# A change to a kernel

A Trainium2 kernel in raw Bass. Each change is traced through the code before it is run; then its result is given, and at the end why.

## The inputs

From the reference program:

~~~python
D_MODEL = 2048
BATCH = 1
SEQ = 256
DEPTH = 1
HEAD_DIM = 64
N_MIXERS = 4
GROUP_WIDTH = D_MODEL // N_MIXERS
N_HEADS = GROUP_WIDTH // HEAD_DIM
NSA_KV_HEADS = 2
NSA_GQA = N_HEADS // NSA_KV_HEADS
CMP_LEN = 32
CMP_STRIDE = 16
SLC_LEN = 64
SLC_TOP = 16
WINDOW = 512
FORCE_BONUS = 1.0e3
N_BUCKETS = 32
MAX_DISTANCE = 1024
CONV_W = 3
CHUNK = 128
Q_BLOCK = 128
D_FF = -(-8 * D_MODEL // (3 * 256)) * 256
NEG_INF = -1.0e30
A_Q_COLS = N_HEADS * HEAD_DIM
A_KV_COLS = 6 * NSA_KV_HEADS * HEAD_DIM
A_GATE_COLS = 3 * N_HEADS
B_COLS = 3 * GROUP_WIDTH
C_COLS = 2 * GROUP_WIDTH
D_COLS = 3 * GROUP_WIDTH
SPLIT_POINTS = (A_Q_COLS, A_Q_COLS + A_KV_COLS, A_Q_COLS + A_KV_COLS + A_GATE_COLS, A_Q_COLS + A_KV_COLS + A_GATE_COLS + B_COLS, A_Q_COLS + A_KV_COLS + A_GATE_COLS + B_COLS + C_COLS)
W_IN_COLS = SPLIT_POINTS[-1] + D_COLS
CHUNK_2 = 64
D_PLE = 256
EPS = 1e-6
POOL_WIDTH = D_MODEL // 2
POOL_WINDOWS = (2, 4, 8, 16)
POOL_GROUPS = len(POOL_WINDOWS)
def setup_inputs(seed=0):
    out = dict(first_inputs(seed))
    for name, value in second_inputs(seed + 1).items():
        if name != "x":
            out[name + "_2"] = value
    return out
def setup_inputs(seed=0):
    import zlib
    import numpy as np
    out = dict(_drawn_inputs(seed))
    spreads = {}
    factors = {'q_gain': 3.347,
     'k_gain': 3.217,
     'mix_norm_gain_2': 3.833,
     'q_lat_gain_2': 8.0,
     'kv_lat_gain_2': 7.998,
     'q_norm_gain_2': 8.0,
     'k_norm_gain_2': 8.0,
     'ffn_norm_gain_2': 17.016,
     'ple_norm_gain_2': 64.0}
    for name, (base, spread) in spreads.items():
        noise = np.random.default_rng([zlib.crc32(name.encode()), seed]).standard_normal(out[name].shape)
        drawn = base * np.exp(spread * noise) if base else spread * noise
        out[name] = __import__('jax').numpy.asarray(drawn.astype(out[name].dtype))
    for name, factor in factors.items():
        out[name] = (out[name] * factor).astype(out[name].dtype)
    return out
~~~

## The kernel

This version passes the check below. Parts that the changes do not touch are left out, as marked.

~~~python
import concourse.bass as bass
from concourse import mybir
from contextlib import ExitStack
import math
import numpy as np
F32 = mybir.dt.float32
F32R = mybir.dt.float32r
I32 = mybir.dt.int32
U32 = mybir.dt.uint32
ALU = mybir.AluOpType
ACT = mybir.ActivationFunctionType
AX = mybir.AxisListType
P = 128
T = 256
NT = T // P
D = 2048
KD = D // P
BANK = 512
HD = 64
NH = 8
# ... lines 21 to 29 left out
CMP_LEN, CMP_STRIDE = 32, 16
N_CMP = (T - CMP_LEN) // CMP_STRIDE + 1
N_CMP0 = (P - CMP_LEN) // CMP_STRIDE + 1
NEG = -1.0e30
# ... lines 34 to 38 left out
TOPK = 16
NKEYS = 128
SLOTS = NH * TOPK
HALF = 32
PQ_TILES = 2 * NH
# ... lines 44 to 46 left out
G_ROWS = 124
# ... lines 48 to 61 left out
class Chain:
    def __init__(self, nc, name):
        self.sem, self.n, self.eng = nc.alloc_semaphore(name), 0, None
    def on(self, eng):
        self.eng = eng
        return self
# ... lines 68 to 72 left out
    def __init__(self, source, view, rounds, last=4):
        self.source, self.view, self.rounds, self.last = source, view, rounds, last
class Ring:
    SLOTS = 4
    PIECE = 2048
    def __init__(self, nc):
        self.nc = nc
        self.buf = nc.alloc_sbuf_tensor("weights", [P, self.SLOTS, self.PIECE], F32)
        self.ready = [nc.alloc_semaphore(f"weights_ready{j}") for j in range(self.SLOTS)]
# ... lines 82 to 85 left out
        self.base = [0] * self.SLOTS
# ... lines 87 to 97 left out
    def fill(self, sp, stream, i, j, fills, wait=True, halves=(0, 1)):
        k = stream.view[0] // 2
        for half in halves:
            if wait:
                sp.wait_ge(self.lo_ready, i * 8 + (2 * (fills + j) + half - 3))
            sp.dma_start(self.raw(j, half, stream), stream.source(i, j)[:, half * k:half * k + k])\
                .then_inc(self.ready[(2 * j + half) % self.SLOTS], 16)
# ... lines 105 to 128 left out
    def split_hi(self, act, stream, i, j, half, skip=0):
        slot = (2 * j + half) % self.SLOTS
        act.wait_ge(self.ready[slot], i * 32 + (self.base[slot] + 16 * (j // 2 + 1)))
# ... lines 132 to 137 left out
        for part, (k, n) in enumerate(self.parts_of(stream)):
# ... lines 139 to 150 left out
        self.fills, self.base = state[0], list(state[1])
    def close(self, stream):
        for slot in range(self.SLOTS):
            self.base[slot] += 8 * (4 * (stream.rounds - 1) + stream.last)
        self.fills += 4 * stream.rounds
def wide(w, width, halves=2):
# ... lines 157 to 163 stand in the diff
        self.X = sb("residual", [P, NT, D], F32)
        self.XN = sb("normed", [P, NT, D], F32)
        self.squared = self.XN
        self.ident = sb("identity", [P, P], F32)
        self.gT = sb("gains", [P, G_ROWS], F32)
        self.ring = Ring(nc)
        self.psum = ps("banks", [P, 8 * BANK], F32)
        self.bank_free = [Signal(nc, f"product_bank_free{t}") for t in range(NT)]
        self.turned = Signal(nc, "transposes_done")
# ... lines 173 to 176 left out
        self.pool_chain, self.sp_chain = Chain(nc, "pool_chain"), Chain(nc, "loads")
# ... lines 178 to 180 left out
        self.rstd = sb("rstd", [P, 36], F32)
        self.att = sb("attention_statistics", [P, 4, NT, NH], F32)
    def bank(self, b, n=BANK, off=0):
        return self.psum[:, b * BANK + off:b * BANK + off + n]
# ... lines 185 to 189 left out
        ch = self.pool_chain.on(pool)
        st, rs = self.stat[:, at:at + count], self.rstd[:, at:at + count]
        ch(pool.tensor_scalar(st, st, 1.0 / n, eps, ALU.mult, ALU.add))
        ch(pool.tensor_tensor(out=rs, in0=st, in1=self.minus_half[:, 0:count], op=ALU.pow))
        if extra != 1.0:
            ch(pool.tensor_scalar(rs, rs, extra, 0.0, ALU.mult, ALU.add))
    def turn(self, jobs, pe, act, dve, start=None):
        tr, rd = self.turned, self.turned_read
        for j, (ins, dst, gains) in enumerate(jobs):
# ... lines 199 to 215 left out
            rows = dst.shape[0]
# ... lines 217 to 220 left out
            for n, gain in parts:
                src, to = self.psum[0:rows, b * BANK + off:b * BANK + off + n], flat[:, off:off + n]
# ... lines 223 to 235 left out
    def gain(self, row, scale_rows=P):
# ... lines 237 to 255 left out
    def features(self, ctx, kc):
        self.scopes += 1
        return [ctx.enter_context(self.nc.sbuf_tensor(f"features_{n}{self.scopes}", [P, kc, T], F32R)) for n in ("hi", "lo")]
    def turn_split(self, src, hT, gains, pe, act, dve, part=None):
# ... lines 260 to 313 left out
    def linear(self, stream, following, hT, src, gains, width, evac, on, norm=None, meanwhile=None, turned=None, begin=None, under=None):
        ring, kc = self.ring, len(gains)
        per = 2 if kc == KD else 4
# ... lines 317 to 434 left out
    def setup(self, first):
# ... lines 436 to 448 left out
        quarter = [slice(0, 4), slice(4, 8), slice(8, KD)]
        with self.block() as block:
# ... lines 451 to 460 left out
            def _(pool):
                ch = self.pool_chain.on(pool)
                ch(pool.memset(self.ident[:, :], 0.0))
                ch(pool.affine_select(out=self.ident[:, :], in_=self.ident[:, :], pattern=[[-1, P]],
                                      compare_op=ALU.not_equal, fill=1.0, base=0, channel_multiplier=1))
# ... lines 466 to 499 left out
        def gpsimd(pool):
# ... lines 501 to 503 left out
            pool.affine_select(out=self.tri[:, :], in_=self.ones[:, :], pattern=[[-1, P]],
                               compare_op=ALU.is_ge, fill=0.0, base=0, channel_multiplier=1)
        return {"sync": sync, "split": split, "squares": squares, "gpsimd": gpsimd}
    def rope_inputs(self, ctx):
        nc, a = self.nc, self.a
        tmp = lambda n, s, d=F32: ctx.enter_context(nc.sbuf_tensor(n, s, d))
        ang, turns, part = [self.XN[:, 1, 1024 + i * 4 * HALF:1024 + (i + 1) * 4 * HALF]
                            .rearrange("p (s t k) -> p s t k", s=2, t=NT) for i in range(3)]
# ... lines 512 to 565 left out
        ch = self.pool_chain.on(pool)
# ... lines 567 to 572 left out
        last = pool.memset(vec[:, T:2 * T], NEG)
# ... lines 574 to 586 left out
    def nsa_under(self, ctx, PR, startup, width, sticks):
        nc, a = self.nc, self.a
        tmp = lambda n, s: ctx.enter_context(nc.sbuf_tensor(n, s, F32))
# ... lines 590 to 596 left out
        S = flat[:, 0:NH * 3 * P]
# ... lines 598 to 618 left out
        scored, shifted, weighed, turned, kept, mixed, out_read = [self.sem("nsa_" + n) for n in (
            "scores", "maxima", "weights", "weights_turned", "weights_kept", "outputs", "outputs_read")]
        conv_gated, moved, sgu_loaded = self.sem("conv_gated"), self.sem("conv_moved"), self.sem("sgu_loaded")
# ... lines 622 to 625 left out
        ST = 4
        stat, rstd = self.stat[:, ST:ST + 26], self.rstd[:, ST:ST + 26]
# ... lines 628 to 637 left out
        rows = lambda h: slice(HD * (h % 2), HD * (h % 2) + HD)
# ... lines 639 to 983 left out
    def ffn(self, streams, following):
        nc, ring = self.nc, self.ring
        up, down = streams
        rounds = up.rounds
        with ExitStack() as ctx:
# ... lines 989 to 991 left out
            with ExitStack() as c2:
# ... lines 993 to 999 left out
                zeros = c2.enter_context(nc.sbuf_tensor("gate_zeros", [P, self.ZEROED * (T - self.ROWS)], F32))
# ... lines 1001 to 1162 left out
    def pool_bands(self, pool, band):
        ch = self.pool_chain.on(pool)
# ... lines 1165 to 1177 left out
        for g, w, lo, n in parts:
            v = band[:, g, lo:lo + n]
            last = pool.affine_select(out=v, in_=v, pattern=[[-1, n]], compare_op=ALU.is_ge, fill=0.0,
                                      base=w - 1, channel_multiplier=1)
# ... lines 1182 to 1186 left out
    def mla(self, stream, following, Z, KV, F):
        nc, a, ring = self.nc, self.a, self.ring
# ... lines 1189 to 1203 left out
        sems = lambda *names: [self.sem("mla_" + n) for n in names]
# ... lines 1205 to 1210 left out
        base = ring.fills
# ... lines 1212 to 1245 left out
        with ExitStack() as ctx:
            tmp = lambda n, s: ctx.enter_context(nc.sbuf_tensor(n, s, F32))
# ... lines 1248 to 1260 left out
            wturned, wkept, mixed, mread, pooled, pread, f_turned, f_hi, f_lo = sems(
# ... lines 1262 to 1270 left out
            BANKS = (4, 5, 6, 7, 4, 5, 6, 7, 5, 6, 7, 3)
# ... lines 1272 to 1305 left out
            with self.block() as block:
# ... lines 1307 to 1533 left out
                def _(dve):
                    ch = self.dve_chain.on(dve)
                    def keep(i):
                        _, dst, g = job(i)
                        dve.wait_ge(turned, i + 1)
                        to, src = dst.rearrange("p a b -> p (a b)"), self.bank(BANKS[i])
                        (dve.tensor_copy(to, src) if g is None else dve.tensor_scalar(to, src, g, None, ALU.mult)).then_inc(kept_dve, 1)
# ... lines 1541 to 1552 left out
                    def outputs(t):
                        dve.wait_ge(weighed, t + 1)
                        ch(dve.reciprocal(inv[:, t, :], sums[:, t, :]))
                        dve.wait_ge(mixed, t + 1)
# ... lines 1557 to 1576 left out
                    for b in range(1, 8):
# ... lines 1578 to 1586 left out
                        if b == 3:
                            rope(dve, ch, rot[:, :, :], kg[:, :, :], None, 1)
                            dve.sem_inc(rotated, 1)
# ... lines 1590 to 1663 left out
    def peer(self, stream):
        nc, a, ring = self.nc, self.a, self.ring
        U0, V0, END = PQ_TILES, PQ_TILES + NKEYS, PQ_TILES + 2 * NKEYS
        STEPS = END + KD
# ... lines 1668 to 1677 stand in the diff
        ROWSUM, SPREAD = 4, 6
        SCORES_AT = 60
        DENSE = T - ROWS
        PAIRS, CHUNKS, SPANS, PLACES = NKEYS // 2, KD // 2, NKEYS // 8, 9
        SPLIT = [V0 - 2, V0 - 1] + [V0 + 1 + k for k in range(6)]
# ... lines 1683 to 1692 left out
        PARTS, HP = 4, 2
        JP = 2 * HP
        LOW = -3.0e38
        FULL = TOPK - TOPK // 4
        slots_of = lambda t: FULL if t == ROW_TILE else TOPK
        rows_d = a["expert_rows"]
        values_d = a["expert_v_2"][0]
        s_d = nc.dram_tensor("expert_scores", (P, NKEYS, DENSE), F32, kind="Internal").ap()
        g_rows, g_d, zeroed = self.g_rows, self.g_d, self.gates_zeroed
# ... lines 1702 to 1705 left out
        with ExitStack() as ctx:
            tmp = lambda n, s, d=F32: ctx.enter_context(nc.sbuf_tensor(n, s, d))
            F = tmp("peer_features", [P, KD, 2, T], F32R)
            ring.parts(ctx)
            scratch = tmp("peer_scratch", [P, 6144])
            qpT = scratch[:, 0:4096].rearrange("p (j t) -> p j t", j=PQ_TILES)
            skT = scratch[:, 4096:6144].rearrange("p (j n) -> p j n", j=PQ_TILES)
            s_in = [XN[:, 1 - b, 0:8 * DENSE].rearrange("p (e t) -> p e t", t=DENSE) for b in range(2)]
# ... lines 1714 to 1721 stand in the diff
                place = q % PLACES
                if place < 2:
                    return applied_first[:, place]
                return F_flat[:, (place - 2) * per_pair:(place - 1) * per_pair].rearrange("p (e h t) -> p e h t", e=2, h=2)
            spill = scratch[:, 4096:6144].rearrange("p (c t) -> p c t", t=T)
# ... lines 1727 to 1732 stand in the diff
            square = scratch[:, 0:4096].rearrange("p (k t) -> p k t", t=T)
            proj = XN[:, :, :].rearrange("p t c -> p (t c)").rearrange("p (k t) -> p k t", t=T)
# ... lines 1735 to 1739 left out
            vif = tmp("top_index_f", [P, JP, TOPK])
            cv, ci = tmp("pair_values", [P, HP, TOPK]), tmp("pair_index", [P, HP, TOPK], U32)
            cab, cf = tmp("pair_parts", [P, 2, HP, TOPK], U32), tmp("pair_parts_f", [P, 2, HP, TOPK])
            io, iof = eg[:, 0, :].bitcast(I32), tmp("count_f", [P, P])
            sm = tmp("gate_sums", [P, HP])
# ... lines 1745 to 1757 stand in the diff
            added, spilled, left = sems("experts_added", "sums_spilled", "sums_left")
# ... lines 1759 to 1763 left out
            gate_left, gate_curved, out_ready, stored = sems(
                "ple_gate_left", "ple_gate_curved", "ple_out_ready", "output_stored")
            gathered = [self.sem(f"peer_rows_gathered{b}") for b in range(BUFS)]
# ... lines 1767 to 1769 left out
            curved, weighed, halved, split, applied, projection_in = sems(
# ... lines 1771 to 1783 left out
            def retrieval(dve, ch):
# ... lines 1785 to 1791 left out
                def tail(q):
                    t, part = tile_of(q), part_of(q)
                    g = gates_of[:, t, part * HP * TOPK:(part + 1) * HP * TOPK].rearrange("p (h k) -> p h k", h=HP)
                    dve.wait_ge(exped, q + 1)
                    ch(dve.tensor_reduce(sm[:, :], g, AX.X, ALU.add))
# ... lines 1797 to 1812 stand in the diff
                    t, part = tile_of(q), part_of(q)
                    area = XN[:, t, part * BANK:(part + 1) * BANK]
                    slots = slice(part * HP * TOPK, (part + 1) * HP * TOPK)
# ... lines 1816 to 1842 left out
                    for half in range(2):
                        m = area.rearrange("p (h k a) -> p h k a", h=HP, k=TOPK)
                        m3 = area.rearrange("p (hk a) -> p hk a", a=TOPK)
                        ch(dve.tensor_tensor(m3, cf[:, half].rearrange("p h k -> p (h k)").unsqueeze(2)
                                             .to_broadcast([P, HP * TOPK, TOPK]),
                                             iof[:, 0:TOPK].unsqueeze(1).to_broadcast([P, HP * TOPK, TOPK]), ALU.is_equal))
                        ch(dve.tensor_tensor(m, m, vif[:, half:JP:2, :].unsqueeze(2)
                                             .to_broadcast([P, HP, TOPK, TOPK]), ALU.mult))
                        ch(dve.tensor_reduce(eg[:, half, slots], m3, AX.X, ALU.add))
# ... lines 1852 to 1868 stand in the diff
                    yield
                yield
                tail(NT * PARTS - 1)
                yield
            with self.block() as block:
                @block.sync
                def _(sp):
                    for f in range(2, FILLS):
# ... lines 1877 to 1883 left out
                        if f == SCORES_AT:
                            sp.wait_ge(chosen, NT * PARTS)
# ... lines 1886 to 1888 left out
                        if f in LOADS:
# ... lines 1890 to 1899 left out
                            sp.dma_start(g_in[g % 2], g_d[:, 8 * g:8 * g + 8, :]).then_inc(g_back[g % 2], 16)
                        if f == END // 2 + 2:
                            sp.wait_ge(split, NKEYS // 2)
# ... lines 1903 to 1908 left out
                def _(pool):
# ... lines 1910 to 1927 stand in the diff
                        if k == 0:
                            pool.wait_ge(chosen, NT * (h // HP) + (t - ROW_TILE) % NT + 1)
                            if h > 0:
                                pool.wait_ge(scattered[t], 16 * h * slots_of(t))
                        pool.indirect_dma_start(out=g_rows[:, :], in_=gates_of[:, t, slot:slot + 1], in_offset=None, compute_op=ALU.add,
                                                out_offset=bass.IndirectOffsetOnAxis(ap=cell_of[:, t, slot:slot + 1], axis=0))\
                            .then_inc(scattered[t], 16)
                    pool.wait_ge(zeroed, 16 * NKEYS // self.ZEROED)
# ... lines 1936 to 1947 stand in the diff
                    pool.wait_ge(*x_squared(KD // 2 + 3))
                    self.rstd_on_pool(pool, D, NT)
                    pool.sem_inc(self.rstd_ready.sem, 1)
                @block.tensor
                def _(pe):
# ... lines 1953 to 1995 left out
                    pe.wait_ge(scores_read, NT * PARTS)
                    for u in range(NKEYS):
                        n, (g, part, pair) = V0 + u, self.value_unit(u)
                        i, j, half = at(n)
                        span = 2 * g + part
                        if part == 0:
# ... lines 2002 to 2011 stand in the diff
                            if u == 0 and c < 3:
                                pe.wait_ge(tile_read, V0 - 2 + c)
# ... lines 2014 to 2016 left out
                            both = self.bank(c, 2 * T).rearrange("p (h t) -> p h t", h=2)[:, :, 0:DENSE]
# ... lines 2018 to 2058 left out
                def _(act):
                    ch = self.act_chain.on(act)
                    def feature_hi(j):
                        act.wait_ge(added, SPANS - 1 if j < 4 else SPANS + j - 4)
                        if j < 4:
                            act.wait_ge(ring.used, piece_done(V0 + 121 + j))
# ... lines 2065 to 2067 left out
                    def spill_sums(act, span):
# ... lines 2069 to 2071 left out
                        for c in range(CHUNKS):
                            if c < CHUNKS - 1:
                                act.wait_ge(applied, (CHUNKS - 1) * span + c + 1)
                            else:
                                act.wait_ge(ring.used, piece_done(V0 + 8 * span + 7))
# ... lines 2077 to 2080 left out
                    for s in range(END):
# ... lines 2082 to 2087 left out
                        if 0 <= s - 2 < V0:
# ... lines 2089 to 2091 left out
                            n = T if s - 2 < U0 else DENSE
                            act.activation(rest[:, s % 2, 0:n], self.bank((s - 2) % 3, n, n), ACT.Copy).then_inc(rest_kept, 1)
                        if s == 1:
# ... lines 2095 to 2106 stand in the diff
                            if q == 0:
                                self.rstd_wait(act)
                            act.wait_ge(scored, q + 1)
                            act.activation(XN[:, t, part * BANK:(part + 1) * BANK], self.bank(6 + q % 2), ACT.Copy,
                                           scale=self.rstd[:, t:t + 1]).then_inc(scores_read, 1)
                        q = (s - RET) // 8 - 1
                        if (s - RET) % 8 == 0 and 0 <= q < NT * PARTS:
                            t, part = tile_of(q), part_of(q)
                            act.wait_ge(shifted, q + 1)
                            g = gates_of[:, t, part * HP * TOPK:(part + 1) * HP * TOPK]
                            act.activation(g, g, ACT.Exp).then_inc(exped, 1)
# ... lines 2118 to 2129 stand in the diff
                            act.wait_ge(normed, g + 1)
                            act.activation(s_in[g % 2], s_in[g % 2], ACT.Gelu_apprx_tanh)\
                                .then_inc(curved, 1)
                        if s > V0 and (s - V0) % 8 == 0:
# ... lines 2134 to 2142 left out
                    def squares(j):
                        if j == 0:
                            act.wait_ge(weighed, NKEYS // 2)
# ... lines 2146 to 2166 left out
                def _(dve):
# ... lines 2168 to 2187 left out
                    def leave_sums(dve, span):
                        for c in range(CHUNKS):
                            dve.wait_ge(spilled, CHUNKS * span + c + 1)
                            dve.tensor_tensor(spill[:, c, 0:DENSE], self.bank(c, DENSE), spill[:, c, 0:DENSE], ALU.add).then_inc(left, 1)
                    def add_sums(dve, span):
                        pieces = [(4 * (span % 2), 4)] if span < SPANS - 1 else [(4 + j, 1) for j in range(4)]
                        n_tokens = T if span >= SPANS - 2 else DENSE
                        for j, n in pieces:
                            c = 2 * (j % 4)
                            dve.wait_ge(left, CHUNKS * span + c + 2 * n)
                            to = XT[:, j:j + n, :, 0:n_tokens]
# ... lines 2199 to 2202 left out
                    for s in range(END):
# ... lines 2204 to 2213 left out
                        if s == 3:
                            self.rstd_wait(dve)
                            for t in range(NT):
                                last = dve.tensor_scalar(S_flat[:, t * P:(t + 1) * P], self.ident[:, :], self.rstd[:, t:t + 1],
                                                         None, ALU.mult)
                            last.then_inc(diag, 1)
                        if 0 <= s - RET < 8 * NT * PARTS + 2:
# ... lines 2221 to 2246 stand in the diff
                            if g == 0:
                                dve.wait_ge(spread_read, 1)
                            dve.wait_ge(s_back[g % 2], 16 * (g // 2 + 1))
# ... lines 2250 to 2259 stand in the diff
                        if s > V0 + 8 and s == (V0 + 121 if s > V0 + 118 else s // 8 * 8 + 6):
                            add_sums(dve, (s - V0) // 8 - 1)
# ... lines 2262 to 2334 left out
    def scaled_to(self, dst, width):
        def evac(eng, t, c, ps):
            to, scale = dst[:, t, bass.ds(c * width, width)], self.rstd[:, t:t + 1]
# ... lines 2338 to 2344 left out
    def run(self):
# ... lines 2346 to 2348 left out
        gate, up, down = kview("w_ffn_gate"), kview("w_ffn_up"), kview("w_ffn_down")
        uq, ukv = kview("w_uq_2"), kview("w_ukv_2")
        WI, WI2, WQ = 450, 352, self.WQ
# ... lines 2352 to 2361 left out
        X, to = self.X, self.scaled_to
# ... lines 2363 to 2365 left out
        with ExitStack() as ctx:
            PR = ctx.enter_context(nc.sbuf_tensor("projections", [P, NT, W_IN_COLS], F32))
# ... lines 2368 to 2380 left out
            turned, under = sticks.rest(s_out, hT)
# ... lines 2382 to 2389 stand in the diff
            Z = ctx.enter_context(nc.sbuf_tensor("projections2", [P, NT, IN2_COLS], F32))
# ... lines 2391 to 2402 left out
class Sticks:
# ... lines 2404 to 2407 left out
    BANKS = (6, 7, 4, 5, 6, 7, 6, 7)
    def __init__(self, k, PR):
        self.k, self.PR = k, PR
        sem = lambda n: k.sem("stick_" + n)
        self.scored, self.negd, self.expd, self.logd, self.soft, self.tailed, self.weighed, self.exped, self.mixed = [sem(n) for n in (
# ... lines 2413 to 2415 left out
        self.gsq, self.grs, self.gdone = [k.sem("group_" + n) for n in ("squares", "rstd", "normed")]
# ... lines 2417 to 2422 left out
    def of(self, x, g):
# ... lines 2424 to 2428 left out
    def rstd(self, g, t):
# ... lines 2430 to 2445 left out
        return act.activation(junk, self.group(g, t) if src is None else src, ACT.Square, accum_out=self.stat(g, t))
# ... lines 2447 to 2450 left out
        return act.activation(self.group(g, 0), src, ACT.Copy, scale=self.rstd(g, 0))
    def scale_dve(self, dve, g, src):
        return dve.tensor_scalar(self.group(g, 1), src, self.rstd(g, 1), None, ALU.mult)
    def begin_act(self, act, n, left):
        k, S = self.k, self.SGU
# ... lines 2456 to 2469 left out
        if n == 47:
# ... lines 2471 to 2476 left out
            act.activation(self.of(self.L, 0), self.of(self.L, 0), ACT.Exp).then_inc(self.expd, 1)
    def begin_dve(self, dve, n):
        k, S = self.k, self.SGU
        ch = k.dve_chain.on(dve)
# ... lines 2481 to 2507 left out
    def begin_pool(self, pool):
        k = self.k
        pool.wait_ge(self.squared, 1)
        k.rstd_on_pool(pool, BANK, NT, eps=1e-5, at=self.SGU + 4)
        pool.sem_inc(self.rs, 1)
        pool.wait_ge(self.gsq, 2)
        k.rstd_on_pool(pool, BANK, 4, at=self.NORM)
        pool.sem_inc(self.grs, 1)
    def rest(self, stream, hT):
        k, PR, ring = self.k, self.PR, self.k.ring
        Z, L, C, v, junk, of, group = self.Z, self.L, self.C, self.v, self.junk, self.of, self.group
# ... lines 2519 to 2670 left out
        nothing = lambda sp: None
        return ({"tensor": tensor_first, "scalar": scalar_first, "vector": vector_first, "gpsimd": gpsimd,
                 "sync": nothing, "sync_end": nothing}, {"tensor": tensor, "act": scalar, "dve": vector})
def gain_table(v):
    rows = np.zeros((P, G_ROWS), np.float32)
    for name, row, k in (("norm_mix", G_MIX, 16), ("norm_ffn", G_FFN, 16), ("mix_norm_gain_2", G_MIX2, 16),
                         ("ffn_norm_gain_2", G_FFN2, 16), ("ple_norm_gain_2", G_PLE, 16), ("group_gain", G_GROUP, 16),
                         ("pool_scale_2", G_POOL, 8), ("q_lat_gain_2", G_QLAT, 4), ("kv_lat_gain_2", G_KVLAT, 4)):
        rows[:, row:row + k] = np.asarray(v[name])[0].reshape(k, P).T
    for name, row in (("q_gain", G_Q), ("k_gain", G_K)):
        for h in range(2):
            rows[HD * h:HD * h + HD, row] = np.asarray(v[name])[0]
    for name, row in (("q_norm_gain_2", G_QN), ("k_norm_gain_2", G_KN)):
# ... lines 2684 to 2703 left out
def kernel(**inputs):
# ... lines 2705 to 2717 left out
    args["expert_rows"] = nc.dram_tensor("in_expert_rows", (NKEYS * NKEYS, D), F32, kind="ExternalInput").ap()
# ... lines 2719 to 2722 left out
~~~

## The check

Each version is built for the chip and then run in the instruction-level simulator with its race detector on. The run must end, and the outputs must be finite and agree with the reference within bounds. A version can fail by a data race, a semaphore race, a deadlock, NaN or inf, wrong values, a read of memory that it has not written, or a refusal by the build. The simulator fills memory that was never written with NaN and refuses most reads of bytes that still belong to an earlier tile. The race detector takes semaphore waits and drains, with what follows from them, as order. Queue order serves between TensorE's matmuls and transposes, except in the row-tile case below; on another engine it does not order a compute instruction's write after an earlier compute instruction's read, whatever the distance. It also counts as data races, when nothing orders them, two engines on one PSUM bank and 32-partition quadrant, reads included; two matmuls from different row tiles of one tiling mode into one bank and quadrant; and two Pool instructions in which different Q7 cores both read or both write the same 16 partitions, the cores being counted from each operand's start partition. A wait on an engine's compute instruction covers its earlier compute instructions. Most reads of SBUF or PSUM bytes last written under another tensor's name are refused, padding included.

## Change 1, to the kernel above

~~~diff
--- before.py
+++ after.py
@@ -157,7 +157,7 @@
     v = w.rearrange("(k p) n -> p k n", p=P)
     return lambda i, j: v[:, 8 * (j % 2):8 * (j % 2) + 8, bass.ds((i * 2 + j // 2) * width, width)]
 class Kernel:
-    WQ, ROWS, ZEROED = 384, 32, 8
+    WQ, ROWS, ZEROED = 384, 42, 8
     def __init__(self, nc, a, out):
         self.nc, self.a, self.out = nc, a, out
         sb, ps = nc.alloc_sbuf_tensor, nc.alloc_psum_tensor
@@ -1668,10 +1668,13 @@
         FILLS = STEPS // 2
         ROW_TILE, RET = NT - 1, 10
         ROWS, BUFS = self.ROWS, 3
-        SUM = [*range(78, 142, 2)]
+        GROUPS = P // ROWS
+        RUNS, USED = -(-SLOTS // GROUPS), GROUPS * ROWS
+        MINE = slice(P - ROWS, P)
+        SUM = [76 + c * 21 // 10 for c in range(31)] + [V0 - 1 + 2 * c for c in range(12)]
         DOTS = SUM[-1] + 2
-        free = [s for s in range(V0 + 17, V0 + 118) if (s - V0) % 16 not in (0, 5, 6, 8, 10, 14)]
-        ADD = [free[k * len(free) // ROWS] for k in range(ROWS)]
+        free = [s for s in range(V0 + 27, V0 + 118) if (s - V0) % 16 not in (0, 5, 6, 8, 10, 14)]
+        ADD = [free[k * len(free) // RUNS] for k in range(RUNS)]
         SCORE = [RET + 8 * q - 4 for q in range(4 * NT)]
         tile_of, part_of = lambda q: (ROW_TILE + q) % NT, lambda q: q // NT
         BACK = [76 + 3 * j for j in range(KD // 2)]
@@ -1714,8 +1717,8 @@
             g_in = [scratch[:, b * 2048:b * 2048 + 8 * DENSE].rearrange("p (e t) -> p e t", t=DENSE) for b in range(2)]
             S = tmp("peer_scores", [P, 2, 2, DENSE])
             S_flat = S[:, :, :, :].rearrange("p a b t -> p (a b t)")
-            dots, row_gate = tmp("row_products", [P, 2, ROWS]), tmp("row_gates", [P, 2, ROWS])
-            row_rstd, sel = tmp("row_rstd", [P, 1]), tmp("row_groups", [P, ROWS])
+            dots, row_gate = tmp("row_products", [P, 2, RUNS])[0:USED], tmp("row_gates", [P, 2, RUNS])[0:USED]
+            row_rstd, sel = tmp("row_rstd", [P, 1])[0:USED], tmp("row_groups", [P, ROWS])
             applied_first = tmp("applied_parts", [P, 2, 2, 2, DENSE], F32R)
             F_flat, per_pair = F[:, :, :, :].rearrange("p k h t -> p (k h t)"), 4 * DENSE
             def parts_of_pair(q):
@@ -1727,6 +1730,7 @@
             eg = tmp("peer_choice", [P, 6, P])
             gates_of, cell_of = eg[:, 2:4, :], eg[:, 4:6, :].bitcast(U32)
             token, token_i = tmp("token_number", [P, NT]), tmp("token_number_i", [P, NT], I32)
+            by_key, past = tmp("cell_steps", [P, 2, NT]), tmp("cells_past_table", [P, 1])
             R = tmp("peer_rstd", [P, T])
             rest = tmp("peer_rest", [P, 2, T])
             XT = self.X[:, :, :].rearrange("p i (j t) -> p j i t", t=T)
@@ -1745,13 +1749,16 @@
             rows, xg = tmp("expert_rows", [P, BUFS, D]), tmp("row_tokens", [P, D])
             row_sum = xg
             att = self.att[:, :, :, :].rearrange("p a t h -> p (a t h)")
-            pick = att[:, 0:ROWS].bitcast(U32)
+            pick = att[:, 0:RUNS].bitcast(U32)
+            lists = [rows[:, 1, 256 * n:256 * n + GROUPS * RUNS] for n in range(4)]
+            picked, picked_turned = lists[0].bitcast(U32), lists[1].bitcast(U32)
             sems = lambda *names: [self.sem("peer_" + n) for n in names]
             rest_kept, keys_in, counted, tile_read, diag, spread, spread_read = sems(
                 "rest_kept", "keys_loaded", "counted", "tile_read", "rstd_diagonal", "rstd_spread", "rstd_kept")
             scored, scores_read, shifted, exped, chosen = sems(
                 "scored", "scores_read", "shifted", "exponentials", "chosen")
             scattered = sems("gates_scattered_first", "gates_scattered_second")
+            moved, row_scale = sems("row_lists_moved", "row_rstd_moved")
             listed, row_summed, row_scores, xg_made, row_tokens, normed = sems(
                 "rows_listed", "rows_summed", "row_scores", "row_tokens_scaled",
                 "row_tokens", "scores_normed")
@@ -1797,16 +1804,22 @@
                     ch(dve.reciprocal(sm[:, :], sm[:, :]))
                     ch(dve.tensor_tensor(g, g, sm[:, :].unsqueeze(2).to_broadcast([P, HP, TOPK]), ALU.mult))
                     if t == ROW_TILE:
-                        for quarter in range(4):
-                            row_gate_part = row_gate[quarter * ROWS:quarter * ROWS + ROWS, 0, part * 8:part * 8 + 8]
-                            k = part * HP * TOPK + quarter * 8
-                            last = dve.tensor_copy(row_gate_part, gates_of[P - ROWS:P, t, k:k + 8])
-                        ch(last)
+                        ch(dve.tensor_copy(lists[2][:, part * HP * TOPK:(part + 1) * HP * TOPK],
+                                           gates_of[:, t, part * HP * TOPK:(part + 1) * HP * TOPK]))
+                        if part == PARTS - 1:
+                            turned = lambda x: x.rearrange("p (q c) -> p c q", q=GROUPS)
+                            full = SLOTS // GROUPS * GROUPS
+                            for of, to in ((picked, picked_turned), (lists[2], lists[3])):
+                                dve.tensor_copy(turned(to)[:, 0:SLOTS // GROUPS, :],
+                                                of[:, 0:full].rearrange("p (c q) -> p c q", q=GROUPS))
+                                last = dve.tensor_copy(turned(to)[:, SLOTS // GROUPS, 0:SLOTS - full], of[:, full:SLOTS])
+                            ch(last)
+                            dve.sem_inc(listed, 1)
                         for quarter in range(3):
                             for of in (gates_of, cell_of):
                                 both = of[:, t, part * HP * TOPK:(part + 1) * HP * TOPK].rearrange("p (h k) -> p h k", h=HP)
-                                last = dve.tensor_copy(both[P - ROWS:P, :, 4 * quarter:4 * quarter + 4],
-                                                       both[ROWS * quarter:ROWS * quarter + ROWS, :, FULL:TOPK])
+                                last = dve.tensor_copy(both[P - 32:P, :, 4 * quarter:4 * quarter + 4],
+                                                       both[32 * quarter:32 * quarter + 32, :, FULL:TOPK])
                         ch(last)
                     dve.sem_inc(chosen, 1)
                 for q in range(NT * PARTS):
@@ -1852,17 +1865,13 @@
                         yield
                     if q == 0:
                         dve.wait_ge(counted, 2)
-                    ch(dve.tensor_scalar(vif[:, 0:2, :].rearrange("p h k -> p (h k)"), eg[:, 0, slots], float(DENSE), token[:, t:t + 1],
+                    ch(dve.tensor_scalar(vif[:, 0:2, :].rearrange("p h k -> p (h k)"), eg[:, 0, slots], by_key[:, 0, t:t + 1], token[:, t:t + 1],
                                          ALU.mult, ALU.add))
-                    ch(dve.scalar_tensor_tensor(out=cell_of[:, t, slots], in0=eg[:, 1, slots], scalar=float(NKEYS * DENSE),
+                    ch(dve.scalar_tensor_tensor(out=cell_of[:, t, slots], in0=eg[:, 1, slots], scalar=by_key[:, 1, t:t + 1],
                                                 in1=vif[:, 0:2, :].rearrange("p h k -> p (h k)"), op0=ALU.mult, op1=ALU.add))
                     if t == ROW_TILE:
-                        for quarter in range(4):
-                            k = slice(part * 32 + quarter * 8, part * 32 + quarter * 8 + 8)
-                            last = dve.scalar_tensor_tensor(out=pick[quarter * 32:quarter * 32 + 32, part * 8:part * 8 + 8],
-                                                            in0=eg[P - ROWS:P, 0, k], scalar=float(NKEYS), in1=eg[P - ROWS:P, 1, k],
-                                                            op0=ALU.mult, op1=ALU.add)
-                        last.then_inc(listed, 1)
+                        ch(dve.scalar_tensor_tensor(out=picked[:, slots], in0=eg[:, 0, slots], scalar=float(NKEYS), in1=eg[:, 1, slots],
+                                                    op0=ALU.mult, op1=ALU.add))
                     ch(dve.tensor_tensor(gates_of[:, t, slots].rearrange("p (h k) -> p h k", h=HP), cv[:, :, :],
                                          cv[:, :, 0:1].to_broadcast([P, HP, TOPK]), ALU.subtract))
                     dve.sem_inc(shifted, 1)
@@ -1910,18 +1919,30 @@
                     self.pool_chain.on(pool)(pool.iota(io, pattern=[[1, P]], base=0, channel_multiplier=0))
                     pool.sem_inc(counted, 1)
                     self.pool_chain.on(pool)(pool.iota(token_i[:, :], pattern=[[P, NT]], base=0, channel_multiplier=1))
-                    self.pool_chain.on(pool)(pool.tensor_copy(token[:, :], token_i[:, :]))
+                    ch = self.pool_chain.on(pool)
+                    pool.memset(by_key[:, 0, :], float(DENSE))
+                    pool.memset(by_key[:, 1, :], float(NKEYS * DENSE))
+                    pool.memset(past[:, :], float(P * NKEYS * DENSE - (NT - 1) * P))
+                    ch(pool.tensor_copy(token[:, :], token_i[:, :]))
+                    for n in range(2):
+                        step = by_key[:, n, ROW_TILE:ROW_TILE + 1]
+                        pool.affine_select(out=step, in_=step, pattern=[[0, 1]], compare_op=ALU.is_ge, fill=0.0,
+                                           base=P - ROWS - 1, channel_multiplier=-1)
+                    ch(pool.affine_select(out=past[:, :], in_=past[:, :], pattern=[[0, 1]], compare_op=ALU.is_ge, fill=0.0,
+                                          base=ROWS - P, channel_multiplier=1))
+                    ch(pool.tensor_tensor(out=token[:, ROW_TILE:ROW_TILE + 1], in0=token[:, ROW_TILE:ROW_TILE + 1], in1=past[:, :],
+                                          op=ALU.add))
                     pool.sem_inc(counted, 1)
                     self.rstd_of_tiles(pool, D)
                     def gather(c):
-                        if c % 8 == 0 and c < ROWS:
-                            pool.wait_ge(listed, c // 8 + 1)
+                        if c == 0:
+                            pool.wait_ge(moved, 16 * 2 * GROUPS)
                         if c >= BUFS:
                             pool.wait_ge(row_summed, 2 * (c - BUFS + 1))
                         else:
                             pool.wait_ge(xg_made, 1)
-                        pool.indirect_dma_start(out=rows[:, c % BUFS, :], out_offset=None, in_=rows_d if c < ROWS else values_d,
-                                                in_offset=bass.IndirectOffsetOnAxis(ap=pick[:, c % ROWS:c % ROWS + 1], axis=0))\
+                        pool.indirect_dma_start(out=rows[0:USED, c % BUFS, :], out_offset=None, in_=rows_d if c < RUNS else values_d,
+                                                in_offset=bass.IndirectOffsetOnAxis(ap=pick[0:USED, c % RUNS:c % RUNS + 1], axis=0))\
                             .then_inc(gathered[c % BUFS], 16)
                     def scatter(t, h, k):
                         slot = h * TOPK + k
@@ -1936,12 +1957,12 @@
                     row_heads, other_heads = [(ROW_TILE, h) for h in range(NH)], [(1 - ROW_TILE, h) for h in range(NH)]
                     heads = row_heads[:1] + [y for pair in zip(row_heads[1:], other_heads) for y in pair] + other_heads[-1:]
                     cells = [(t, h, k) for t, h in heads for k in range(slots_of(t))]
-                    early, mixed = 124, 4
-                    for n, cell in enumerate(cells[:early]):
+                    early, mixed = 116, 4
+                    for cell in cells[:early]:
                         scatter(*cell)
-                        if n < BUFS:
-                            gather(n)
-                    for c in range(BUFS, 2 * ROWS):
+                    for c in range(BUFS):
+                        gather(c)
+                    for c in range(BUFS, 2 * RUNS):
                         gather(c)
                         for cell in cells[early + mixed * (c - BUFS):early + mixed * (c - BUFS + 1)]:
                             scatter(*cell)
@@ -2002,10 +2023,10 @@
                             pe.wait_ge(split, 8 * g + pair + 1)
                         ring.wait(pe, i, j, half)
                         if g == NKEYS // 16 - 1 and pair == 6:
-                            pe.wait_ge(row_summed, 4 * ROWS)
+                            pe.wait_ge(row_summed, 4 * RUNS)
                             for c in range(CHUNKS):
                                 d = (CHUNKS * part + c) * P
-                                pe.matmul(self.bank(c, ROWS, T + DENSE), row_sum[:, d:d + P], sel[:, :], start=False, stop=False)
+                                pe.matmul(self.bank(c, ROWS, T + DENSE), row_sum[0:USED, d:d + P], sel[0:USED, :], start=False, stop=False)
                         wh, wl = [w[:, half, :].rearrange("p (e d) -> p e d", e=2) for w in (ring.hi, ring.lo)]
                         applied_pair = parts_of_pair(8 * g + pair)
                         for c in (range(CHUNKS) if u > 0 else [*range(3, CHUNKS), *range(3)]):
@@ -2095,12 +2116,21 @@
                             self.sum_squares(x, act, None)
                         if s == 5:
                             act.dma_start(rows[:, 0, :], a["ffn_norm_gain_2"].to_broadcast([P, D])).then_inc(row_tokens, 16)
-                            for quarter in range(4):
-                                act.dma_start(xg[quarter * ROWS:quarter * ROWS + ROWS, :], self.X[P - ROWS:P, NT - 1, :])\
+                            for q in range(GROUPS):
+                                act.dma_start(xg[q * ROWS:q * ROWS + ROWS, :], self.X[MINE, NT - 1, :])\
                                     .then_inc(row_tokens, 16)
                         if s == 6:
                             act.wait_ge(spread, 1)
                             act.activation(R[:, :], self.bank(3, T), ACT.Copy).then_inc(spread_read, 1)
+                        if s == 9:
+                            for q in range(GROUPS):
+                                act.dma_start(row_rstd[q * ROWS:q * ROWS + ROWS, :], self.rstd[MINE, NT - 1:NT]).then_inc(row_scale, 16)
+                        if s == RET + 60:
+                            act.wait_ge(listed, 1)
+                            for q in range(GROUPS):
+                                mine, to = slice(q * RUNS, (q + 1) * RUNS), slice(q * ROWS, (q + 1) * ROWS)
+                                act.dma_start(pick[to, :], picked_turned[MINE, mine]).then_inc(moved, 16)
+                                act.dma_start(row_gate[to, 0, :], lists[3][MINE, mine]).then_inc(moved, 16)
                         if s - 2 in SCORE:
                             q = SCORE.index(s - 2)
                             t, part = tile_of(q), part_of(q)
@@ -2118,12 +2148,13 @@
                         if s - 2 in BACK:
                             j = BACK.index(s - 2)
                             if j == 0:
-                                act.wait_ge(row_tokens, 80)
+                                act.wait_ge(row_tokens, 16 * (GROUPS + 1))
                                 act.wait_ge(self.squares.sem, self.squares.at(2))
                             act.wait_ge(*x_turned(j + 1))
                             act.activation(XT[:, j], self.bank(5).rearrange("p (i t) -> p i t", t=T), ACT.Copy).then_inc(self.turned_read["act"].sem, 1)
                         if s == DOTS + 1:
                             act.wait_ge(row_scores, 1)
+                            act.wait_ge(row_scale, 16 * GROUPS)
                             act.activation(row_gate[:, 1, :], row_gate[:, 1, :], ACT.Gelu_apprx_tanh,
                                            scale=row_rstd[:, 0:1]).then_inc(row_scores, 1)
                         for g in [g for g in range(NKEYS // 8) if CURVE[g] == s]:
@@ -2221,26 +2252,26 @@
                             next(choose)
                         if s == 8:
                             dve.wait_ge(spread, 1)
-                            for quarter in range(4):
-                                ch(dve.tensor_copy(row_rstd[quarter * 32:quarter * 32 + 32, :], self.rstd[P - ROWS:P, NT - 1:NT]))
-                            ch(dve.tensor_reduce(sel[:, :], self.ident[:, :].rearrange("p (q t) -> p t q", q=4), AX.X, ALU.add))
+                            ch(dve.tensor_reduce(sel[:, :], self.ident[:, 0:USED].rearrange("p (q t) -> p t q", q=GROUPS), AX.X, ALU.add))
                         if s == 10:
-                            dve.wait_ge(row_tokens, 80)
-                            ch(dve.tensor_tensor(xg[:, :], xg[:, :], rows[:, 0, :], ALU.mult))
+                            dve.wait_ge(row_tokens, 16 * (GROUPS + 1))
+                            ch(dve.tensor_tensor(xg[0:USED, :], xg[0:USED, :], rows[0:USED, 0, :], ALU.mult))
+                            for to in (lists[1], lists[3]):
+                                ch(dve.memset(to[:, GROUPS * RUNS - 1:GROUPS * RUNS], 0.0))
                             dve.sem_inc(xg_made, 1)
                         for c in [c for c, at_step in enumerate(SUM) if at_step == s]:
                             dve.wait_ge(gathered[c % BUFS], 16 * (c // BUFS + 1))
-                            row = rows[:, c % BUFS, :]
-                            dve.tensor_tensor_reduce(row, row, xg[:, :], 1.0, 0.0, ALU.mult, ALU.add, dots[:, 0, c:c + 1])\
+                            row = rows[0:USED, c % BUFS, :]
+                            dve.tensor_tensor_reduce(row, row, xg[0:USED, :], 1.0, 0.0, ALU.mult, ALU.add, dots[:, 0, c:c + 1])\
                                 .then_inc(row_summed, 2)
                         for c in [c for c, at_step in enumerate(ADD) if at_step == s]:
-                            dve.wait_ge(gathered[(ROWS + c) % BUFS], 16 * ((ROWS + c) // BUFS + 1))
-                            row, weight = rows[:, (ROWS + c) % BUFS, :], row_gate[:, 0, c:c + 1]
-                            dve.wait_ge(row_summed, 2 * (ROWS + c))
+                            dve.wait_ge(gathered[(RUNS + c) % BUFS], 16 * ((RUNS + c) // BUFS + 1))
+                            row, weight, to = rows[0:USED, (RUNS + c) % BUFS, :], row_gate[:, 0, c:c + 1], row_sum[0:USED, :]
+                            dve.wait_ge(row_summed, 2 * (RUNS + c))
                             if c == 0:
-                                last = dve.tensor_scalar(row_sum[:, :], row, weight, None, ALU.mult)
+                                last = dve.tensor_scalar(to, row, weight, None, ALU.mult)
                             else:
-                                last = dve.scalar_tensor_tensor(out=row_sum[:, :], in0=row, scalar=weight, in1=row_sum[:, :],
+                                last = dve.scalar_tensor_tensor(out=to, in0=row, scalar=weight, in1=to,
                                                                 op0=ALU.mult, op1=ALU.add)
                             last.then_inc(row_summed, 2)
                         for g in [g for g in range(NKEYS // 8) if CURVE[g] - 1 == s]:
@@ -2250,10 +2281,11 @@
                             dve.tensor_tensor(s_in[g % 2], s_in[g % 2], R[:, 0:DENSE].unsqueeze(1).to_broadcast([P, 8, DENSE]), ALU.mult)\
                                 .then_inc(normed, 1)
                         if s == DOTS:
-                            dve.wait_ge(row_summed, 2 * ROWS)
+                            dve.wait_ge(row_summed, 2 * RUNS)
                             dve.tensor_copy(row_gate[:, 1, :], dots[:, 0, :]).then_inc(row_scores, 1)
                         if s == DOTS + 2:
                             dve.wait_ge(row_scores, 2)
+                            dve.wait_ge(moved, 16 * 2 * GROUPS)
                             ch(dve.tensor_tensor(row_gate[:, 0, :], row_gate[:, 0, :], row_gate[:, 1, :], ALU.mult))
                         if s > V0 and (s - V0) % 8 == 0:
                             leave_sums(dve, (s - V0) // 8 - 1)
@@ -2382,8 +2414,8 @@
             self.linear(s_out, s_up, hT, None, self.gains_of(G_GROUP, KD), BANK, self.add_out, ("dve", "dve"), turned=turned, under=under)
             self.turn_split_close(range(KD))
         dense = T - self.ROWS
-        self.g_rows = nc.dram_tensor("expert_gates", (P * NKEYS * dense, 1), F32, kind="Internal").ap()
-        self.g_d = self.g_rows.rearrange("(p e t) o -> p e (t o)", e=NKEYS, t=dense)
+        self.g_rows = nc.dram_tensor("expert_gates", (P * NKEYS * dense + P, 1), F32, kind="Internal").ap()
+        self.g_d = self.g_rows[0:P * NKEYS * dense, :].rearrange("(p e t) o -> p e (t o)", e=NKEYS, t=dense)
         self.gates_zeroed = self.sem("expert_gates_zeroed")
         self.ffn((s_up, s_down), s_in2)
         with ExitStack() as ctx:
~~~

### Trace

1. Hunks in order.
 - `ROWS` 32 → 42, so `DENSE` = 256 − 42 = 214.
 - Constants: `GROUPS` = 128 // 42 = 3, `RUNS` = ceil(128/3) = 43, `USED` = 126, `MINE` = partitions 86..127; new `SUM`, `free`, `ADD`.
 - `dots`, `row_gate`, `row_rstd` are cut to 126 partitions; `sel` is [128, 42].
 - New tensors `by_key` and `past`; `lists` lies in `rows[:, 1]`; new semaphores `moved` and `row_scale`.
 - `tail`: transposed slot lists, and a fold with 32 written out.
 - `retrieval`: cell numbers use a per-partition `by_key`; picks go to `picked`.
 - Pool: builds `by_key` and `past`; gathers run on 126 partitions; the interleaving of scatters with gathers changes.
 - PE: the row matmul has K = 126, N = 42.
 - ACT: DMAs fill `xg`, `row_rstd`, `pick`, `row_gate`.
 - DVE: sums and adds over 126 partitions, new waits.
 - `g_rows` gets P elements past the table.

2. Schedule. `V0` = 16 + 128 = 144. `SUM` has 31 + 12 = 43 entries: 76, 78, 80, ..., c=30 gives 139, then 143, 145, ..., 165. `DOTS` = 167, the gate product is at 169, and `free` starts at 171. `free` runs to 260 with 10 of every 16 steps kept, so it holds more than 43 entries and `ADD` has no repeat. The last add is at or before 261 = V0 + 117, ahead of the PE wait `4 * RUNS` = 172 in group 7, pair 6. The increments are 43·2 + 43·2 = 172. The counts agree.

3. Shapes. `pick = att[:, 0:43]`, and `att` holds 4·2·8 = 64 columns. A list is 129 columns in a 256-column pitch. `8 * DENSE` = 1712, inside 2048. `parts_of_pair` uses 7·856 = 5992 of 8192. `bank(c, 42, 470)` ends at 512, exactly one bank, beside the dense columns 256..469. Tensors sized by `DENSE` shrink and the new and grown ones add a few hundred bytes, so space is no concern.

4. Is any operand at an odd start partition? `MINE` starts at 86 and destinations at 42 and 84, but those appear only in DMAs. DVE, ACT and PE operands start at 0, or, in the fold, at 96 against 0, 32 and 64. The fold pairs have a single tensor input each. K = 126 leaves the matmul over all four row groups. Legal.

5. Slot lists. `turned(to)[c, q]` is `to[q*43 + c]`. The first copy moves slots 0..125 to c = 0..41; the second moves 126 and 127 to c = 42, q = 0, 1. Entry 128 remains, and the s==10 memset of `to[:, 128:129]` writes it in lists 1 and 3. Its index is 0 and its gate is 0, so the gathered row adds nothing. `picked` is written for all four parts with `ch` before the last tail, and `lists[2]` likewise before its turn. Every byte read has a writer under the name `expert_rows`.

6. Do `lists` and the gathers collide in `rows[:, 1]`? DVE writes, `ch(last)` waits, then `dve.sem_inc(listed, 1)`. ACT at s = 70 waits `listed` ≥ 1 and issues six DMAs, +96 on `moved`. Pool waits `16 * 2 * GROUPS` = 96 in `gather(0)`, before `gather(1)`. A full count means all six landed. `lists[0]` and `lists[2]` are done by then too. Ordered.

7. Can ACT at step 70 deadlock? `tail(6)` is the row tile's part 3. ACT exponentiates q = 6 at RET + 56 = 66, before step 70. After the loop the generator yields once and then runs `tail(7)`, that is step RET + 65; the same offset would put `tail(6)` at RET + 57. The exact yields are in omitted lines, so this is likely rather than proved.

8. Row scale. At s = 9 ACT reads `self.rstd`; it passed `rstd_wait` at s = 8 (`SCORE[0]` = 6). Three DMAs give 48, and `row_scale` is waited at 48 before the gelu at 168. `row_tokens`: one gain DMA and three token DMAs = 64, as both waits say. `sel` takes 126 identity columns as 3 × 42, which gives one where p % 42 == t. Both rest on full counts.

9. Pool setup. Three memsets precede `ch(pool.tensor_copy(token...))`, whose wait covers them. The selects keep `by_key` for 85 − p ≥ 0 and `past` for p ≥ 86. The chained select covers both `by_key` selects, and `counted` rises afterwards. All operands start at partition 0. For p ≥ 86 of tile 1 the token becomes total + p, where total = 128·128·214 = 3,506,176; the cell is at most total + 127, inside the enlarged table and below 2^24. Other cells use tokens 0..213. In bounds.

10. The fold. Partitions 96..127 give up their own slots 0..11 to slots 12..15 of partitions 0..95. Row gates were copied to `lists[2]` first, and row indices come from `eg` directly. Partitions 86..95 still scatter, to the cells past the table. Real contributions of 0..85 all survive once.

11. Are the extra cells safe? The scatter is an accumulate. Tail elements total+86..total+95 are hit by partitions 86..95 on every slot, and in slots 8..11 again by folded copies in 118..127. Inside a head, successive slots have no wait; only `k == 0` waits `scattered`. The Trainium skill's DMA page warns that unordered accumulates on the same bytes lose additions. The value lost is never used: `g_d` is `self.g_rows[0:P*NKEYS*dense]` and the loads read only `g_d`. Whether a detector resolves these dynamic addresses is not shown. A conservative whole-table footprint would already have conflicted among one head's slots in the unchanged loop, but exact addresses would expose this new overlap. This stays a real risk of a data race.

12. Are those elements initialised? The zeroing count is `16 * NKEYS // ZEROED`, with zeros sized 8·214, which matches `g_d`; no printed line zeroes the tail. The accumulate therefore reads old tail bytes, and NaN may remain there. It cannot reach an output, for the reason in step 11. A strict read check on an accumulate destination would refuse it, so this is open as well.

13. Scatter supply. Cells: 8·12 + 8·16 = 224. Early 116 leaves 108, or 27 gathers of 4, c = 3..29. `gather(29)` waits for sum 26 at step 130, before V0. The early part reaches only row head 4 and other head 3, needing `chosen` ≤ 5, which DVE reaches without any gather. The placement of the loads of `g_d` is omitted; no cycle appears in printed lines. `gathered` counts cycle over 3 buffers, +16 each, and a reuse waits `row_summed` of the earlier owner.

14. Weighing. Counts, layout, ownership and live arithmetic close. The riskiest new access is the scatter beyond the table, repeated without order and onto unzeroed bytes; the slice `self.g_rows[0:P * NKEYS * dense, :]` keeps its values out of every result, but does not itself order them. If the checker follows those dynamic accumulates, a data race is the likeliest failure, with an unwritten read next. Since the results are unaffected and the rest is consistent, a pass is somewhat more likely than not.

Verdict before the run: it passes the check (chance of passing: 60 in 100).

### Result

The version failed with a data race.

~~~text
RaceCondition: Single-core race (core 0)
READ(expert_gates) without proper synchronization with prior op WRITE(expert_gates) that updates peer_gates_scattered_second to 16, but this READ only waited on peer_gates_scattered_second >= 0. Both are SDMA packets (numbered per (queue, engine) ring, over the whole run, in the order their producers registered them): prior is packet #34 on SWDGE queue 0 (qPoolDynamic) engine 13; current is packet #35 on SWDGE queue 0 (qPoolDynamic) engine 13: same ring (engine 13), but no packet from #34 up to (not including) #35 carries DMB, and a bit on the later packet itself orders nothing before it. Reme [cut]
Prior Instruction I-9755 :  PL DMACopy out=[dt.float32@expert_gates_set:[[1, 3506304], [1, 1]]] in=[dt.float32@peer_choice_set+384:[[768, 128], [1, 1]], dt.uint32@peer_choice_set+640:[[768, 128], [1, 1]], R[Pool_last_index_9753]] queue=qPoolDynamic mode=Copy oob_is_err=True cce_op=AluOpType.add single_packet=False ant_dge_precooked=False  update:S[peer_gates_scattered_second]+=16
Current Instruction I-9758 :  PL DMACopy out=[dt.float32@expert_gates_set:[[1, 3506304], [1, 1]]] in=[dt.float32@peer_choice_set+385:[[768, 128], [1, 1]], dt.uint32@peer_choice_set+641:[[768, 128], [1, 1]], R[Pool_last_index_9756]] queue=qPoolDynamic mode=Copy oob_is_err=True cce_op=AluOpType.add single_packet=False ant_dge_precooked=False  update:S[peer_gates_scattered_second]+=16
~~~

## Trying a fix

Step 11 found it. I-9755 and I-9758 scatter adjacent columns, 384 and 385 of `peer_choice`; engine 13's packet #35 reads `expert_gates` unordered after #34's write. Partitions 86..95 need a separate cell per slot, including folded ones. Step 12's unwritten tail also needs zeros.

~~~diff
--- before.py
+++ after.py
@@ -1731,5 +1731,6 @@
             gates_of, cell_of = eg[:, 2:4, :], eg[:, 4:6, :].bitcast(U32)
             token, token_i = tmp("token_number", [P, NT]), tmp("token_number_i", [P, NT], I32)
-            by_key, past = tmp("cell_steps", [P, 2, NT]), tmp("cells_past_table", [P, 1])
+            by_key, past = tmp("cell_steps", [P, 2, NT]), tmp("cells_past_table", [P, 2])
+            past_zeros = tmp("zeros_past_table", [P, TOPK])
             R = tmp("peer_rstd", [P, T])
             rest = tmp("peer_rest", [P, 2, T])
@@ -1759,5 +1760,5 @@
                 "scored", "scores_read", "shifted", "exponentials", "chosen")
             scattered = sems("gates_scattered_first", "gates_scattered_second")
-            moved, row_scale = sems("row_lists_moved", "row_rstd_moved")
+            moved, row_scale, past_zeroed = sems("row_lists_moved", "row_rstd_moved", "past_table_zeroed")
             listed, row_summed, row_scores, xg_made, row_tokens, normed = sems(
                 "rows_listed", "rows_summed", "row_scores", "row_tokens_scaled",
@@ -1868,4 +1869,7 @@
                     ch(dve.tensor_scalar(vif[:, 0:2, :].rearrange("p h k -> p (h k)"), eg[:, 0, slots], by_key[:, 0, t:t + 1], token[:, t:t + 1],
                                          ALU.mult, ALU.add))
+                    if t == ROW_TILE:
+                        ch(dve.scalar_tensor_tensor(out=vif[:, 0:2, :], in0=iof[:, 0:TOPK].unsqueeze(1).to_broadcast([P, 2, TOPK]),
+                                                    scalar=past[:, 1:2], in1=vif[:, 0:2, :], op0=ALU.mult, op1=ALU.add))
                     ch(dve.scalar_tensor_tensor(out=cell_of[:, t, slots], in0=eg[:, 1, slots], scalar=by_key[:, 1, t:t + 1],
                                                 in1=vif[:, 0:2, :].rearrange("p h k -> p (h k)"), op0=ALU.mult, op1=ALU.add))
@@ -1923,5 +1927,9 @@
                     pool.memset(by_key[:, 0, :], float(DENSE))
                     pool.memset(by_key[:, 1, :], float(NKEYS * DENSE))
-                    pool.memset(past[:, :], float(P * NKEYS * DENSE - (NT - 1) * P))
+                    pool.memset(past[:, 0:1], float(P * NKEYS * DENSE - (NT - 1) * P))
+                    pool.memset(past[:, 1:2], float(P))
+                    ch(pool.memset(past_zeros[:, :], 0.0))
+                    pool.dma_start(g_rows[P * NKEYS * DENSE:P * NKEYS * DENSE + P * TOPK, :].rearrange("(p k) o -> p (k o)", k=TOPK),
+                                   past_zeros[:, :]).then_inc(past_zeroed, 16)
                     ch(pool.tensor_copy(token[:, :], token_i[:, :]))
                     for n in range(2):
@@ -1929,7 +1937,7 @@
                         pool.affine_select(out=step, in_=step, pattern=[[0, 1]], compare_op=ALU.is_ge, fill=0.0,
                                            base=P - ROWS - 1, channel_multiplier=-1)
-                    ch(pool.affine_select(out=past[:, :], in_=past[:, :], pattern=[[0, 1]], compare_op=ALU.is_ge, fill=0.0,
+                    ch(pool.affine_select(out=past[:, :], in_=past[:, :], pattern=[[0, 2]], compare_op=ALU.is_ge, fill=0.0,
                                           base=ROWS - P, channel_multiplier=1))
-                    ch(pool.tensor_tensor(out=token[:, ROW_TILE:ROW_TILE + 1], in0=token[:, ROW_TILE:ROW_TILE + 1], in1=past[:, :],
+                    ch(pool.tensor_tensor(out=token[:, ROW_TILE:ROW_TILE + 1], in0=token[:, ROW_TILE:ROW_TILE + 1], in1=past[:, 0:1],
                                           op=ALU.add))
                     pool.sem_inc(counted, 1)
@@ -1955,4 +1963,5 @@
                             .then_inc(scattered[t], 16)
                     pool.wait_ge(zeroed, 16 * NKEYS // self.ZEROED)
+                    pool.wait_ge(past_zeroed, 16)
                     row_heads, other_heads = [(ROW_TILE, h) for h in range(NH)], [(1 - ROW_TILE, h) for h in range(NH)]
                     heads = row_heads[:1] + [y for pair in zip(row_heads[1:], other_heads) for y in pair] + other_heads[-1:]
@@ -2415,5 +2424,5 @@
             self.turn_split_close(range(KD))
         dense = T - self.ROWS
-        self.g_rows = nc.dram_tensor("expert_gates", (P * NKEYS * dense + P, 1), F32, kind="Internal").ap()
+        self.g_rows = nc.dram_tensor("expert_gates", (P * NKEYS * dense + P * 16, 1), F32, kind="Internal").ap()
         self.g_d = self.g_rows[0:P * NKEYS * dense, :].rearrange("(p e t) o -> p e (t o)", e=NKEYS, t=dense)
         self.gates_zeroed = self.sem("expert_gates_zeroed")
~~~

Past-table cells become total + p + 128k, k = 0..15, so the 160 cells of one head are distinct, folded ones too; a head's first scatter waits for the previous head. All 2048 tail cells are zeroed and awaited. New costs include 68 bytes per partition, one semaphore and one DVE instruction per row part. Real cells gain zero. The chief risks are a hidden space or semaphore limit, and a second fault in the row-list path. Chance of passing: 72 in 100.

The patched version passed the check.

The run confirms that distinct cells, with the tail zeroed, pass the check; the patched version was not run on a chip. The patch cures the overlap and keeps the change whole, at the price of a longer table, 68 bytes per partition, one semaphore with its wait, a zeroing memset and DMA, one more memset for `past`, and one DVE instruction per row part. "Step 12's unwritten tail also needs zeros" goes beyond the runs: the message names only a race, and the zeroing was not tested alone.

## Why change 1 failed

The check counts unordered accesses to the same memory, at least one of them a write, as a race and does not exempt values that are never read. Before the change `P - ROWS` was 96, so the fold replaced slots 0..11 of every row token. A chip could lose additions in the shared cells, by the Trainium skill's DMA page, but `g_d` excludes them: results are unharmed (not run on a chip).

The trace in hindsight. Step 11 found the pair and kept it as a risk, but left it undecided: "Whether a detector resolves these dynamic addresses is not shown." Its own next remark went most of the way. The unchanged loop already issues one head's slots without waits, through an output spanning the whole table, and that kernel passes. So the detector either uses the actual cells or leaves such accumulates out. The check names no such exemption, so the new equal cells were to be counted as a race.

Step 14 then let "keeps its values out of every result" weigh towards a pass, though the check names unordered accesses, not harmful values.

Step 12's second suspicion, the unzeroed tail, drew no refusal before the first run stopped at the race, though I-9755 had already scattered onto it; the patched version zeroes the tail.

To carry over. When unwanted accumulate-scatter entries are sent to dump cells, check that each cell is named once across all unordered DMAs, and within each one, even if it is never read. When a row count stops matching a hard-wired fold, list which partitions still scatter entries of their own.
